# A change to a kernel

A Trainium2 kernel in Tile. Each change is traced through the code before it is run; then its result is given, and at the end why.

## The inputs

From the reference program:

~~~python
D_MODEL = 1024
BATCH = 1
SEQ = 128
DEPTH = 1
DEC_BATCH = 1
DEC_SEQ = 1024
PAST_LEN = 128
GRID_W = 64
MLA_HEADS = 8
Q_LORA = 384
KV_LORA = 256
QK_NOPE = 64
QK_ROPE = 32
V_DIM = 64
QK_SCALE = (QK_NOPE + QK_ROPE) ** -0.5
QBLK = 128
ROPE_BASE = 10000.0
HG_HEADS = 8
HG_DK = 64
HG_DV = 64
CHUNK = 16
D_FF = 2816
EPS = 1e-6
N_MOD = 9
MLA_W = MLA_HEADS * V_DIM
HG_KW = HG_HEADS * HG_DK
HG_W = HG_HEADS * HG_DV
IN_SPLITS = (Q_LORA, KV_LORA, QK_ROPE, HG_KW, HG_KW, HG_KW, HG_W, HG_W, D_MODEL, D_MODEL)
D_IN = Q_LORA + KV_LORA + QK_ROPE + 3 * HG_KW + 2 * HG_W + 2 * D_MODEL
kernel_name = "hybrid_mla_hgrn2_prefix_dit_step"
_drawn_inputs = setup_inputs
def setup_inputs(seed: int = 0) -> dict:
    key = jax.random.key(seed)
    ks = list(jax.random.split(key, 32))
    D = D_MODEL
    def nrm(shape, s=1.0):
        return s * jax.random.normal(ks.pop(), shape, jnp.float32)
    def gain(shape):
        return 1.0 + nrm(shape, 0.1)
    return {
        "x_prompt": nrm((BATCH, SEQ, D)),
        "x_sample": nrm((DEC_BATCH, DEC_SEQ, D)),
        "cache_ckv": nrm((DEC_BATCH, DEPTH, PAST_LEN, KV_LORA)),
        "cache_krope": nrm((DEC_BATCH, DEPTH, PAST_LEN, QK_ROPE)),
        "state_hgrn": nrm((DEC_BATCH, DEPTH, 2, HG_HEADS, HG_DK, HG_DV), 0.5),
        "c": nrm((DEC_BATCH, D)),
        "c_ctx": nrm((D,)),
        "w_ada": nrm((DEPTH, D, N_MOD * D), 0.5 * D ** -0.5),
        "b_ada": nrm((DEPTH, N_MOD * D), 0.01),
        "norm_g": gain((DEPTH, 3, D)),
        "ffn1_w1": nrm((DEPTH, D, D_FF), D ** -0.5),
        "ffn1_w3": nrm((DEPTH, D, D_FF), D ** -0.5),
        "ffn1_w2": nrm((DEPTH, D_FF, D), D_FF ** -0.5),
        "ffn2_w1": nrm((DEPTH, D, D_FF), D ** -0.5),
        "ffn2_w3": nrm((DEPTH, D, D_FF), D ** -0.5),
        "ffn2_w2": nrm((DEPTH, D_FF, D), D_FF ** -0.5),
        "w_in": nrm((DEPTH, D, D_IN), D ** -0.5),
        "q_norm_g": gain((DEPTH, Q_LORA)),
        "w_qb": nrm((DEPTH, Q_LORA, MLA_HEADS * (QK_NOPE + QK_ROPE)), Q_LORA ** -0.5),
        "kv_norm_g": gain((DEPTH, KV_LORA)),
        "w_kvb": nrm((DEPTH, KV_LORA, MLA_HEADS * (QK_NOPE + V_DIM)), KV_LORA ** -0.5),
        "w_up_attn": nrm((DEPTH, MLA_W, D), MLA_W ** -0.5),
        "hg_gamma": nrm((2, DEPTH + 1, HG_KW), 0.5),
        "hg_norm_g": gain((DEPTH, HG_DV)),
        "w_up_rec": nrm((DEPTH, HG_W, D), HG_W ** -0.5),
        "w_out": nrm((DEPTH, D, D), D ** -0.5),
        "final_g": gain((D,)),
    }
def setup_inputs(seed=0):
    import zlib
    import numpy as np
    out = dict(_drawn_inputs(seed))
    spreads = {}
    factors = {'cache_ckv': 8.0,
     'cache_krope': 8.0,
     'state_hgrn': 8.0,
     'b_ada': 2.716,
     'q_norm_g': 8.0,
     'w_qb': 2.747,
     'hg_norm_g': 5.551}
    for name, (base, spread) in spreads.items():
        noise = np.random.default_rng([zlib.crc32(name.encode()), seed]).standard_normal(out[name].shape)
        drawn = base * np.exp(spread * noise) if base else spread * noise
        out[name] = __import__('jax').numpy.asarray(drawn.astype(out[name].dtype))
    for name, factor in factors.items():
        out[name] = (out[name] * factor).astype(out[name].dtype)
    return out
~~~

## The kernel

This version passes the check below. Parts that the changes do not touch are left out, as marked.

~~~python
from contextlib import ExitStack
from functools import partial
from itertools import chain, islice
import concourse.bass as bass
import concourse.tile as tile
from concourse import mybir
from concourse.bass import ts
F32 = mybir.dt.float32
F32R = mybir.dt.float32r
BF16 = mybir.dt.bfloat16
U8 = mybir.dt.uint8
AF = mybir.ActivationFunctionType
# ... lines 13 to 16 left out
P = 128
D = 1024
KT = D // P
TL = 1024
TC = 128
T = TL + TC
# ... lines 23 to 27 left out
ORDER = (2, 0, 1)
# ... lines 29 to 35 left out
QW = T // 4
QUARTERS = [(q * QW, (q + 1) * QW) for q in range(4)]
QS = 3, 0, 1, 2
QORDER = [QUARTERS[q] for q in QS]
# ... lines 40 to 42 left out
GROUPS = (3, 2), (7, 3), (13, 3)
# ... lines 44 to 47 left out
    lo, hi = span(c)
# ... lines 49 to 56 left out
def drain(g, other):
    while True:
        try:
            next(g)
        except StopIteration as e:
            return e.value
        next(other, None)
def weave(gens):
    gens = list(gens)
    while gens:
        for g in list(gens):
            try:
                yield next(g)
            except StopIteration:
                gens.remove(g)
REC = (QUARTERS[1][0], QUARTERS[2][1])
class Trunk:
    def __init__(self, tc, a, o):
        self.tc, self.nc, self.a, self.o = tc, tc.nc, a, o
    def run(self):
        self.part, self.mode, self.chunks, self.bg = {}, "ffn1", ORDER, iter(())
        nc, tc, a = self.nc, self.tc, self.a
        with ExitStack() as st:
            self.cp = st.enter_context(tc.tile_pool(name="cp", bufs=1))
            self.wp = st.enter_context(tc.tile_pool(name="wp", bufs=1))
            self.tp = st.enter_context(tc.tile_pool(name="tp", bufs=27))
            self.dp = st.enter_context(tc.tile_pool(name="dp", bufs=1, space=DRAM))
            self.consts()
            self.xs = self.dp.tile([KT, P, T], F32, name="xs")
            self.modt = self.cp.tile([P, 9, KT, 2], F32, name="modt")
            self.gs = self.cp.tile([P, 3, KT, 2], F32, name="gs")
            with ExitStack() as s1:
# ... lines 89 to 95 stand in the diff
                self.ffn_pools(s1)
                self.merge()
                self.ffn_fast(1, 8, 3)
    def start(self):
        nc, a, pp, fp = self.nc, self.a, self.pp, self.fp
        pin = self.tc.keep_in_program_order
        sc = fp.tile([P, KT, 32], F32, name="sc")
        nc.vector.memset(sc, 0.0)
        pin(nc.scalar.activation(sc[:, :, 0:2], self.cc, AF.Silu))
        sel = fp.tile([P, 2, 2], F32, name="sel")
        iv = self.ident.rearrange("p (v h r) -> p v h r", v=2, h=2)
        nc.vector.tensor_add(sel, iv[:, :, 0, 0:2], iv[:, :, 1, 0:2])
        b1 = fp.tile([P, KT], F32, name="b1")
        nc.vector.tensor_scalar(b1, self.bada[:, 1], 1.0, None, ALU.add)
        raw = [self.wp.tile([P, KT, P], F32, tag="raw", bufs=2, name="raw") for _ in range(2)]
        self.x = [self.tt(F32, f"x{k}") for k in range(KT)]
        self.new_rs()
        self.alloc_b(0)
        wa = {}
        def load(what):
            for c in what:
                if c in "ab":
                    j = "ab".index(c)
                    pin(nc.sync.dma_start(raw[j], a["w13"][0, 0, j]))
                elif c == "w":
                    k = len(wa)
                    wa[k] = [self.wide("wada")[:, :D].rearrange("p (k n) -> p k n", k=KT) for _ in range(2)]
                    for v in range(2):
                        pin(nc.sync.dma_start(wa[k][v], a["w_a01"][k, v]))
                else:
                    k = int(c)
                    pin(nc.sync.dma_start(self.x[k][:, :T], a["xT"][k]))
# ... lines 128 to 156 left out
        def square(k, v, n):
            c = ts(v, n)
            sq = self.rs[:, c] if k == 0 else self.half("sq")[:, :n]
            pin(nc.scalar.activation(sq, self.x[k][:, c], AF.Square))
            return c, sq
        def add(c, sq):
            pin(nc.vector.tensor_add(self.rs[:, c], self.rs[:, c], sq))
        def unit(j, q, k):
            (wh, wl), (xh, xl), n = ws[j], self.B[q][k // 4], cols[q]
            term = wh[:, k], wl[:, k], xh[:, k % 4, :n], xl[:, k % 4, :n]
            self.mm3(ps[j, q], [term], start=k == 0, stop=k == KT - 1, pin=pin)
        var = {}
        def stat(c):
            p = pp.tile([P, CW], F32, tag="ps1", bufs=1, name="nps")
            pin(nc.tensor.matmul(p, self.ones, self.rs[:, ts(c, CW)], start=True, stop=True))
            var[c] = self.half("var")[:, :CW]
            pin(nc.scalar.copy(var[c], p))
        def root(c):
            r, v = self.rs[:, ts(c, CW)], var[c]
# ... lines 176 to 181 left out
        def next_raw(j):
            t = self.wp.tile([P, KT, P], F32, tag="raw", bufs=2, name="raw")
# ... lines 184 to 186 left out
        def gate(q):
            t = self.gated[q] = self.slim("sl")
            pin(nc.vector.tensor_mul(t, ps[0, q][:, :QW], self.rs[:, slice(*QUARTERS[q])]))
        self.lnexp()
        load("wa0wb1w2w")
        ws, homes = [], ("up", "dn", "up", "dn", "up", "dn", "st")
        cols = {q: QW + 2 * (q == QS[0]) for q in QS}
        units = [(j, q) for q in QS for j in range(2)][:7]
        ps = {u: self.bank(t, "ps", cols[u[1]]) for u, t in zip(units, homes)}
        vectors(0, sums(0))
        for k in range(KT):
# ... lines 198 to 203 left out
            sq = [square(k, c, CW) for c in ORDER] if last else [square(k, v, 2 * QW) for v in range(2)]
            if k and not last:
                row = sums(k + 1)
            if k:
                for v in sq:
                    add(*v)
            order = sorted(units) if k == 0 else units
            for n, (j, q) in enumerate(order):
# ... lines 212 to 218 left out
                if last and 2 < n < 6:
                    stat(ORDER[n - 3])
                    if n == 5:
                        w1 = self.hl(next_raw(0), [P, KT, P], nc.vector, pin)
                    root(ORDER[n - 3])
# ... lines 224 to 231 left out
        ps[1, QS[-1]] = self.bank("ps1", "ps")
# ... lines 233 to 236 left out
    def new_rs(self):
        self.rs = self.tt(F32, "rs")
    def tt(self, dt, name):
        return self.tp.tile([P, TW], dt, tag="T", name=name)
    def consts(self):
# ... lines 242 to 248 left out
        self.ones = cp.tile([P, P], F32, name="ones")
        nc.vector.memset(self.ones, 1.0 / D)
# ... lines 251 to 253 left out
        self.ng = self.vec[:, 72:96].rearrange("p (m k) -> p m k", m=3)
        self.fg = self.vec[:, 96:104]
        self.qg = self.vec[:, 104:107]
        self.kg = self.vec[:, 107:109]
        self.hg = self.vec[:, 109:110]
        g0, g1 = self.vec[:, 110:118], self.vec[:, 118:126]
        mx = cp.tile([P, 8], F32, name="lbmx")
        e0 = cp.tile([P, 8], F32, name="lbe0")
        e1 = cp.tile([P, 8], F32, name="lbe1")
        nc.vector.tensor_tensor(mx, g0, g1, ALU.max)
        nc.vector.tensor_sub(e0, g0, mx)
        nc.vector.tensor_sub(e1, g1, mx)
        nc.scalar.activation(e0, e0, AF.Exp)
        nc.scalar.activation(e1, e1, AF.Exp)
        nc.vector.tensor_add(mx, e0, e1)
        nc.vector.reciprocal(mx, mx)
        self.lb = cp.tile([P, 8], F32, name="lb")
        self.lb1 = cp.tile([P, 8], F32, name="lb1")
        nc.vector.tensor_mul(self.lb, e0, mx)
        nc.vector.tensor_scalar(self.lb1, self.lb, -1.0, 1.0, ALU.mult, ALU.add)
        nc.vector.tensor_scalar(self.lb, self.lb, LB_MIN, None, ALU.max)
    def ffn_pools(self, st):
        tc = self.tc
        self.st = "st", 1
        self.nt, self.hfb = (("hf", 3), 3) if self.mode == "ffn1" else (("sl", 4), 3)
        self.fp = st.enter_context(tc.tile_pool(name="fp", bufs=1, reuse_waits="tile"))
        self.pp = st.enter_context(tc.tile_pool(name="pp", bufs=1, space=PSUM, reuse_waits="tile"))
    def hl(self, raw, shape, eng=None, pin=lambda i: i, home=None):
        if home == "half":
            wh, wl = [[self.half(n, F32R)[:, : D // 2] for _ in range(2)] for n in ("wxh", "wxl")]
            for v in range(2):
                src = raw[:, 0, ts(v, D // 2)]
# ... lines 286 to 293 stand in the diff
                self.nc.vector.tensor_sub(wl[:, k], raw[:, k], wh[:, k])
            return wh, wl
        if home == "low":
            wh, wl = [self.wp.tile(shape, F32R, tag=t, bufs=3, name=t) for t in ("wh", "wl")]
            self.nc.scalar.copy(wh, raw)
            n = shape[1] // 2
            for v in range(2):
                k = ts(v, n)
                self.nc.vector.tensor_sub(wl[:, k], raw[:, k], wh[:, k])
            return wh, wl
        if home:
            wh, wl = [home(n)[:, :D].rearrange("p (o d) -> p o d", o=1) for n in ("wxh", "wxl")]
        else:
            wh = self.wp.tile(shape, F32R, tag="wh", bufs=3, name="wh")
            wl = self.wp.tile(shape, F32R, tag="wl", bufs=3, name="wl")
        pin(self.nc.scalar.copy(wh, raw))
        pin((eng or self.nc.gpsimd).tensor_sub(wl, raw, wh))
        return wh, wl
    def load_w(self, src, kt, m, pin=lambda i: i, home=None):
        raw = self.wp.tile([P, kt, m], F32, tag="raw", bufs=2, name="raw")
        pin(self.nc.sync.dma_start(raw, src))
        return self.hl(raw, [P, kt, m], None, pin, home)
    def ada_sum(self, ms, cb, w2, small):
        nc, a = self.nc, self.a
        HD = D // 2
        acc = small("adac")[:, : 32 * len(ms)].rearrange("p (m h k s) -> p m h k s", m=len(ms), h=2, k=KT)
        junk = small("junk").bitcast(BF16)[:, :HD]
        w2 = w2("wada")
        ws = [w2[:, :HD], w2[:, HD : 2 * HD]]
        units = [(h, i, k) for h in range(2) for i in range(len(ms)) for k in range(KT)]
        def load(n):
            h, i, k = units[n]
            nc.sync.dma_start(ws[n % 2], a["w_aT"][ms[i] - 2, k, :, ts(h, HD)])
        cs = None
        for n, (h, i, k) in enumerate(units):
# ... lines 329 to 340 left out
            for s in range(2):
                o = acc[:, i, h, k, s : s + 1]
# ... lines 343 to 347 left out
            if h and k == KT - 1:
                nc.vector.tensor_add(acc[:, i, 0], acc[:, i, 0], acc[:, i, 1])
                b = self.bada[:, ms[i]].unsqueeze(2).to_broadcast([P, KT, 2])
                nc.vector.tensor_tensor(self.modt[:, ms[i]], acc[:, i, 0], b, ALU.add)
# ... lines 352 to 362 left out
                self.ng[:, m // 3].unsqueeze(2).to_broadcast([P, KT, 2]),
                ALU.add,
                ALU.mult,
            )
    def alloc_h(self):
        hl = [(self.tt(F32R, f"xh{k}"), self.tt(F32R, f"xl{k}")) for k in range(KT)]
        self.xh, self.xl = zip(*hl)
    def behind(self, ins, *first):
        for f in first:
            self.tc.add_manual_dep(
                ins.ins,
                f.ins.name,
                mybir.DependencyInfo(mybir.DependencyClass.NoSync, mybir.DependencyReason.DATA),
                reason="function table",
            )
        return ins
    def lnexp(self):
        return self.tc.keep_in_program_order(self.nc.scalar.preload_act_table_set("natural_log_exp_and_others"))
    def rstd(self, r, ps, w=CW, out=None, pin=lambda i: i):
        nc = self.nc
        n = QW if self.mode == "ffn2" else CW
        if w > n:
            t = self.half("rt")[:, :w]
        else:
            t = self.fp.tile([P, n], F32, tag="hf", bufs=self.hfb, name="rt")[:, :w]
        pin(nc.scalar.activation(r, ps, AF.Ln, bias=self.epst))
        pin(nc.scalar.activation(r, r, AF.Exp, scale=-0.5))
        nc.vector.scalar_tensor_tensor(t, ps, EPS, r, ALU.add, ALU.mult)
        nc.vector.scalar_tensor_tensor(t, t, -0.5, r, ALU.mult, ALU.mult)
        nc.vector.scalar_tensor_tensor(r if out is None else out, t, 1.5, r, ALU.add, ALU.mult)
    def stat(self, c, k):
        nc = self.nc
# ... lines 395 to 407 stand in the diff
        cs = slice(lo, hi)
        rs = self.rs[:, cs]
        if self.mode != "mix":
            rs = self.bank("ps1", "rsp", hi - lo)
        last, tail = self.mode == "mix", i == 2 and c == QORDER[-1]
        if last:
            with self.tc.high_priority(offset=600):
                self.stat_end(c, rs)
        else:
            self.stat_end(c, rs)
        yield
        for k in range(KT):
            if tail:
                t = self.half("xn")[:, : hi - lo]
            else:
                t = self.fp.tile([P, hi - lo], F32, tag=self.nt[0], bufs=self.nt[1], name="xn")
            if last:
                for a, b, s in segs(c):
                    v, th, tl = t[:, a - lo : b - lo], self.xh[k][:, a:b], self.xl[k][:, a:b]
                    g, sh = self.gs[:, i, k, s : s + 1], self.modt[:, 3 * i, k, s : s + 1]
                    rv = rs[:, a - lo : b - lo]
                    nc.vector.scalar_tensor_tensor(v, self.x[k][:, a:b], g, rv, ALU.mult, ALU.mult)
                    nc.scalar.activation(th, v, AF.Identity, bias=sh)
                    nc.vector.scalar_tensor_tensor(tl, v, sh, th, ALU.add, ALU.subtract)
                yield
                continue
            nc.vector.tensor_mul(t, self.x[k][:, cs], rs)
            for a, b, s in segs(c):
                v = t[:, a - lo : b - lo]
                g, sh = self.gs[:, i, k, s : s + 1], self.modt[:, 3 * i, k, s : s + 1]
                nc.scalar.activation(v, v, AF.Identity, scale=g, bias=sh)
            if i == 2:
                q, r, j = self.place(c)
                nc.sync.dma_start(self.hd[r, k % 4][:, 2 * (k // 4) + j], t)
                th, tl = [v[:, k % 4] for v in self.B[q][k // 4]]
            else:
                th, tl = self.xh[k][:, cs], self.xl[k][:, cs]
            nc.scalar.copy(th, t)
            (nc.vector if tail else nc.gpsimd).tensor_sub(tl, t, th)
            yield
    def place(self, c):
        q = c[0] // QW
        r = int(q in PAIRS[1])
        return q, r, PAIRS[r].index(q)
    def stat_end(self, c, out=None):
        if c == self.chunks[0]:
            self.lnexp()
# ... lines 455 to 462 stand in the diff
            g = self.gs[:, 0, k, s : s + 1]
            xv = self.x[k][:, lo:hi]
            hv, lv = [t[:, k % 4, lo - q * QW : hi - q * QW] for t in self.B[q][k // 4]]
            pin(nc.scalar.activation(hv, xv, AF.Identity, scale=g))
            pin(nc.vector.scalar_tensor_tensor(lv, xv, g, hv, ALU.mult, ALU.subtract))
    def mm3(self, ps, terms, start=True, stop=True, pin=lambda i: i):
        nc = self.nc
        n = len(terms)
# ... lines 471 to 477 stand in the diff
            try:
                next(g)
            except StopIteration as e:
                return e.value
    def dense_g(self, w, c, tag, bufs, m=P):
        wh, wl = w
        ps = self.pp.tile([m, CW], F32, tag=tag, bufs=bufs, name=tag)
        cs = slice(c * CW, (c + 1) * CW)
        terms = [(wh[:, k], wl[:, k], self.xh[k][:, cs], self.xl[k][:, cs]) for k in range(KT)]
        self.mm3(ps, terms[:4], stop=False)
        yield
        self.mm3(ps, terms[4:], start=False)
        return ps
    def down(self, ws, hs, gm, c, m, tag="dn", bufs=3):
        nc = self.nc
        lo, hi = span(c)
        cs = slice(lo, hi)
        ps = self.pp.tile([P, hi - lo], F32, tag=tag, bufs=bufs, name=tag)
        self.mm3(ps, [(wh, wl, hh[:, cs], hl[:, cs]) for (wh, wl), (hh, hl) in zip(ws, hs)])
        for a, b, s in segs(c):
            nc.vector.scalar_tensor_tensor(
                self.x[m][:, a:b],
                ps[:, a - lo : b - lo],
                self.modt[:, gm, m, s : s + 1],
                self.x[m][:, a:b],
                ALU.mult,
                ALU.add,
            )
    def down_group(self, w2, fs, hs, gm, ws=None):
        ws = ws or [self.load_w(w2[f], 1, D) for f in fs]
        for m in range(KT):
            for c in self.chunks:
# ... lines 510 to 513 left out
    def down_last(self, w2, fs, hs, gm, nxt, early={}):
# ... lines 515 to 518 left out
        ws = [early.get(i) or self.load_w(w2[fs[i]], 1, D, home=spare if i == 3 else None) for i in o]
# ... lines 520 to 528 left out
        tail = iter(())
        for c in self.chunks:
            cs = slice(*span(c))
            for m in range(KT):
# ... lines 533 to 535 left out
                if m:
                    next(tail, None)
            for _ in tail:
                pass
            tail = self.norm(c, nxt)
        self.tail = tail
    def down_final(self, ws, hs, gm):
        nc, pin = self.nc, self.tc.keep_in_program_order
        self.lnexp()
        fin = iter(())
        for lo, hi in FINAL:
            n, first, last = hi - lo, (lo, hi) == FINAL[0], (lo, hi) == FINAL[-1]
            steps = (0, 0, 1, 0, 1, 2, 2, 0) if last else (0, 0, 1, 1, 2, 2, 2, 2)
            acc = self.rs[:, lo:hi]
# ... lines 550 to 557 left out
            for m in range(KT):
# ... lines 559 to 573 left out
                sq = self.half("sq")[:, :n] if m else acc
                pin(nc.scalar.activation(sq, xv, AF.Square))
                if last and m > 3:
                    pend.append(sq)
                    if m == 4:
                        stat = self.pp.tile([P, n], F32, tag="up", bufs=3, name="nps")
                        pin(nc.tensor.matmul(stat, self.ones, acc, start=True, stop=False))
                elif m:
                    pin((nc.gpsimd if first else nc.vector).tensor_add(acc, acc, sq))
                if m > 5 and pend:
                    pin(nc.tensor.matmul(stat, self.ones, pend.pop(0), start=False, stop=False))
# ... lines 585 to 587 left out
            if last:
                for i, sq in enumerate(pend):
                    pin(nc.tensor.matmul(stat, self.ones, sq, start=False, stop=i == len(pend) - 1))
                own = self.final(lo, hi, pin, stat)
                next(own)
                for _ in range(3):
                    next(fin)
                next(own)
                for _ in chain(fin, own):
# ... lines 597 to 599 left out
    def final(self, lo, hi, pin, ps=None):
        nc, n = self.nc, hi - lo
        r = self.rs[:, lo:hi]
        if ps is None:
            ps = self.pp.tile([P, n], F32, tag="st", bufs=1, name="nps")
            pin(nc.tensor.matmul(ps, self.ones, r, start=True, stop=True))
        pin(nc.scalar.activation(r, ps, AF.Ln, bias=self.epst))
        pin(nc.scalar.activation(r, r, AF.Exp, scale=-0.5))
# ... lines 608 to 625 left out
        nc.vector.memset(self.onesb, 0.0)
        nc.vector.memset(self.onesb[0:64, 0:64], 1.0 / 64)
        nc.vector.memset(self.onesb[64:128, 64:128], 1.0 / 64)
        self.onesq = cp.tile([P, P], F32, name="onesq")
        nc.vector.memset(self.onesq, 1.0 / 384)
        self.onesk = cp.tile([P, P], F32, name="onesk")
        nc.vector.memset(self.onesk, 1.0 / 256)
    def mixer(self):
        nc, tc = self.nc, self.tc
        dram = lambda n, sh: self.dp.tile(sh, F32, name=n)
        self.sg = dram("sgates", [2, KT, P, T])
        self.orec = dram("orec", [4, 2, P, T])
        self.oat = dram("oat", [4, P, T])
        self.ahead = dram("ahead", [KT, P, REC[1] - REC[0]])
        self.wrec = dram("wrec", [KT // 2, 2, P, KT * P])
        with ExitStack() as st:
            self.fp = st.enter_context(tc.tile_pool(name="hp", bufs=1, reuse_waits="tile"))
            self.pp = st.enter_context(tc.tile_pool(name="pp", bufs=1, space=PSUM, reuse_waits="tile"))
            self.st, self.nt, self.hfb = ("sm", 3), ("t", 3), 2
            self.hgrn()
        with ExitStack() as st:
            self.kp = self.fp = st.enter_context(tc.tile_pool(name="kp", bufs=1, reuse_waits="tile"))
            self.pp = st.enter_context(tc.tile_pool(name="pp", bufs=1, space=PSUM, reuse_waits="tile"))
            self.attn()
    def proj(self, w, c, m=P):
        return self.dense(w, c, "mm", self.mmb, m)
    def proj_g(self, w, c):
        return self.dense_g(w, c, "mm", self.mmb)
    def sigm(self, ps):
        s = self.fp.tile([P, CW], F32, tag="sg", bufs=3, name="sg")
        self.sigs.append(self.behind(self.nc.scalar.activation(s, ps, AF.Sigmoid), *self.roots[-6:]))
# ... lines 657 to 667 stand in the diff
                    fs[r, lo + o : hi + o], s[r], AF.Identity, scale=self.lb1[r, h : h + 1], bias=self.lb[r, h : h + 1]
                )
            out["nf"] = out.get("nf", 0) + 1
            yield
    def proj_q(self, i, out):
        q = out["q"] = self.tt(F32, "q")
        w = self.load_w(self.a["w_in"][i], KT, P, home="pieces" if i == 2 else "low")
        for c in ORDER:
            ps = yield from self.proj_g(w, c)
            s = self.sigm(ps)
            with self.tc.high_priority(offset=150):
                self.nc.vector.tensor_mul(q[:, c * CW : (c + 1) * CW], ps, s)
            out["nq"] = out.get("nq", 0) + 1
            yield
    def proj_v(self, i, out):
        nc = self.nc
        V = out["V"] = self.tt(F32, "V")
        w = self.load_w(self.a["w_in"][i], KT, P, home="pieces" if i == 3 else "low")
        for c in ORDER:
            ps = yield from self.proj_g(w, c)
            t = self.fp.tile([P, CW], F32, tag="t", bufs=3, name="t")
            nc.scalar.copy(t, ps)
            self.later.append(partial(self.turn_v, out, c, t))
            yield
    def turn_v(self, out, c, t):
        pt = self.pp.tile([P, CW], F32, tag="sm", bufs=3, name="vt")
        for j in range(3):
            self.nc.tensor.transpose(pt[:, ts(j, P)], t[:, ts(j, P)], self.ident)
        self.nc.scalar.copy(out["V"][:, c * CW : (c + 1) * CW], pt)
        out["nv"] = out.get("nv", 0) + 1
    def group(self, *steps):
        for s in steps:
            if s is not None:
                next(s, None)
        later, self.later = self.later, []
        for f in later:
            f()
    def norm_gate(self, pair):
# ... lines 706 to 708 left out
        sq = self.tt(F32, "osq")[:, :T]
        nc.scalar.activation(sq, oT[:, :T], AF.Square)
        held = pair["held"] = []
        def norm():
            table = self.behind(self.lnexp(), *self.sigs[-12:])
            for b in ORDER:
                self.rec_norm(b, oT, sq, table)
# ... lines 716 to 718 left out
        self.later.append(norm)
# ... lines 720 to 724 left out
    def proj_gate(self, i, p, pair):
# ... lines 726 to 728 left out
        oT, held = pair["o"], pair["held"]
        w = self.load_w(self.a["w_in"][i], KT, P, home="low")
        def put(cs, s):
            nc.gpsimd.tensor_mul(s, oT[:, cs], s)
            hi = self.fp.tile([P, CW], F32R, tag="t", bufs=3, name="ohi")
            nc.scalar.copy(hi, s)
            lo = s.bitcast(F32R)
            nc.gpsimd.tensor_sub(lo, s, hi)
            for v, t in enumerate((hi, lo)):
                nc.sync.dma_start(self.orec[p, v][:, cs], t.bitcast(F32))
        for c in ORDER:
            ps = yield from self.proj_g(w, c)
            s = self.sigm(ps)
            with self.tc.high_priority(offset=150):
                nc.vector.tensor_mul(s, ps, s)
            f = partial(put, slice(c * CW, (c + 1) * CW), s)
            if "normed" in pair:
                f()
            else:
                held.append(f)
            yield
    def proj_sg(self, j):
        w = self.load_w(self.a["w_in"][20 + j], KT, P, home="low")
        for c in ORDER:
            s = self.sigm((yield from self.proj_g(w, c)))
            self.nc.sync.dma_start(self.sg[j // KT, j % KT][:, c * CW : (c + 1) * CW], s)
            yield
    def hgrn(self):
        nc, pin = self.nc, self.tc.keep_in_program_order
        self.mmb = 2
        for tag, n in (("lv", 3), ("sm", 3), ("mm", 2)):
            self.pp.tile([P, 512], F32, tag=tag, bufs=n, name=tag)
        f32 = lambda n, sh: self.fp.tile(sh, F32, name=n)
        A, B = slice(0, 64), slice(64, P)
        self.kr = {m: f32(f"kr{m}", [P, CW]) for m in (8, 16, 32, 64)}
# ... lines 764 to 770 stand in the diff
        def feed(h):
            p = h // 2
            r = [self.proj_f(5 * p + h % 2, h, heads[h])]
            if h % 2 == 0:
                r += [self.proj_q(5 * p + 2, pairs[p]), self.proj_v(5 * p + 3, pairs[p])]
            return r
        def scan_of(h):
            p = h // 2
            if h % 2 == 0:
                pairs[p]["o"] = self.tt(F32, "oT")
            d = heads[h]
            d["pair"] = pairs[p]
            d["h"], d["QP"], d["As"] = h, self.tt(F32, "QP"), {}
            d["Gall"] = self.fp.tile([P, 9], F32, tag="Gall", bufs=2, name="Gall")
            return d
        def work_of(h):
            p = h // 2
            work = feed(h + 1) if h + 1 < H else []
            if h and h % 2 == 0:
                work = work + [sgs.pop(), self.beside(sgs.pop(), pairs[p - 1])]
                work += [self.proj_gate(5 * p - 1, p - 1, pairs[p - 1])]
            while len(work) < 4 - (h == 3) + (h == H - 1):
                work.append(sgs.pop())
# ... lines 794 to 801 stand in the diff
                    pin(nc.vector.memset(t[:, :, 3:4], 1.0))
                d = scan_of(0)
                pre = self.scan_pre(d, ORDER[0])
            if i == 13:
                for t in self.A1 + [self.A2] + list(self.kr.values()):
                    pin(nc.vector.memset(t, 0.0))
            next(pre, None)
        for _ in pre:
            pass
        self.group()
        work = chain.from_iterable(map(work_of, range(H)))
        old = cur = out = last = None
        for p in range(H * NCH + 1):
            h, n = divmod(p, NCH)
            old, cur, pre = cur, None, iter(())
            if h < H:
                cur = self.scan_lev(d, ORDER[n])
            if p + 1 < H * NCH:
                h1, n1 = divmod(p + 1, NCH)
                while min(heads[h1].get("nf", 0), pairs[h1 // 2].get("nq", 0)) <= n1:
                    next(work)
                if n1 == 0:
                    last, d = d, scan_of(h1)
                pre = self.scan_pre(d, ORDER[n1])
            def slots(k):
                for _ in range(k):
                    next(work, None)
                    next(pre, None)
            self.group(old, cur)
            slots(3)
            self.group(old, cur, old, out)
            slots(2 + p % 2)
# ... lines 834 to 851 left out
    def split_up(self, p):
        nc = self.nc
        raw = self.wp.tile([P, KT, P], F32, tag="raw", bufs=2, name="raw")
        for i in range(2):
            nc.sync.dma_start(raw[:, 4 * i : 4 * i + 4], self.a["w_up"][2 * p + i][:, 4:8])
        for i, w in enumerate(self.hl(raw, [P, KT, P], home="low")):
            nc.sync.dma_start(self.wrec[p, i], w.rearrange("p k m -> p (k m)").bitcast(F32))
    def load_up(self, p):
        r = []
        for i, tag in enumerate(("wh", "wl")):
            w = self.wp.tile([P, KT, P], F32R, tag=tag, bufs=3, name=tag)
# ... lines 863 to 865 left out
    def tmp(self, n, bufs=1, sh=(P, CW)):
        return self.fp.tile(list(sh), F32, tag=n, bufs=bufs, name=n)
    def scan_pre(self, d, b):
        nc = self.nc
        fs, q, QP, hh = d["f"], d["pair"]["q"], d["QP"], d["h"] % 2
        A, B = slice(0, 64), slice(64, P)
        c0 = b * CW
        X, Y = self.XY
# ... lines 874 to 907 left out
        bc = lambda t, m: t.unsqueeze(2).to_broadcast([t.shape[0], t.shape[1], m])
# ... lines 909 to 913 left out
    def scan_lev(self, d, b):
        nc = self.nc
        QP, hh, Gall = d["QP"], d["h"] % 2, d["Gall"]
        A, B = slice(0, 64), slice(64, P)
        c0 = b * CW
        tmp = self.tmp
        if b == ORDER[0]:
            d["dS"] = self.fp.tile([P, 9, 64], F32, tag="dS", bufs=2, name="dS")
            S = d["S"] = self.fp.tile([P, 8, 64], F32, tag="S", bufs=2, name="S")
# ... lines 923 to 925 left out
        A1, A2 = self.A1[self.cnt % 2], self.A2
        self.cnt += 1
        Kb, Qb, KE, Tm = d["pre"]
        Af = d["As"][b] = tmp("Af", 6, (P, 3, P))
        bc = lambda t, m: t.unsqueeze(2).to_broadcast([t.shape[0], t.shape[1], m])
# ... lines 931 to 944 left out
        for dst, mi, (_, ps) in zip((A1, A2), (0, 1), pair):
# ... lines 946 to 993 left out
        assert d["pair"]["nv"] > ORDER.index(b)
# ... lines 995 to 1000 left out
    def scan_out(self, d):
        nc = self.nc
        h, V, QP, Gall, S, dS = d["h"], d["pair"]["V"], d["QP"], d["Gall"], d["S"], d["dS"]
        A, B = slice(0, 64), slice(64, P)
# ... lines 1005 to 1026 left out
    def rec_norm(self, c, oT, sq, table):
        nc = self.nc
        cs = slice(c * CW, (c + 1) * CW)
        ps = self.pp.tile([P, CW], F32, tag="sm", bufs=3, name="ops")
        nc.tensor.matmul(ps, self.onesb, sq[:, cs], start=True, stop=True)
        self.rstd(sq[:, cs], ps, pin=lambda i: self.roots.append(self.behind(i, table)))
        nc.vector.scalar_tensor_tensor(oT[:, cs], oT[:, cs], self.hg, sq[:, cs], ALU.mult, ALU.mult)
    def attn(self):
# ... lines 1035 to 1038 left out
        self.behind(self.lnexp(), *self.sigs[-12:])
# ... lines 1040 to 1044 left out
        with tc.tile_pool(name="np", bufs=1, reuse_waits="tile") as self.fp:
# ... lines 1046 to 1068 left out
            def put_q(i, c, t):
                cs = slice(c * CW, (c + 1) * CW)
                nc.scalar.copy(qn[i][0][:, cs], t)
                eng = nc.vector if c == ORDER[-1] else nc.gpsimd
# ... lines 1073 to 1096 left out
            for i, _ in enumerate(self.keys(0, ck, ckc, KT_[0:2], ktc[0:2], kv[0], ("mm", 3))):
# ... lines 1098 to 1100 left out
        with tc.tile_pool(name="ap", bufs=1, reuse_waits="tile") as self.fp:
            self.heads(qn, ck, ckc, KT_, ktc, rope, kv[1], sums)
    def heads(self, qn, ck, ckc, KT_, ktc, rope, w0, sums):
# ... lines 1104 to 1121 left out
        mm = "mm", 3
        q0, q1 = [self.queries(h, qn, rope, Q[h], qc, mm) for h in range(2)]
# ... lines 1124 to 1162 left out
    def normed(self, i0, n, ones, gain, put):
        nc = self.nc
        ws = [self.load_w(self.a["w_in"][i0 + i], KT, P) for i in range(n)]
        def unit(c):
            tt = self.fp.tile([P, T], F32, tag="nt", bufs=2, name="nt")
            sq = self.fp.tile([P, 2, CW], F32, tag="nsq", bufs=2, name="nsq")
            for i in range(n):
# ... lines 1170 to 1172 left out
                nc.scalar.activation(sq[:, min(i, 1)], ps, AF.Square)
                if i:
                    nc.gpsimd.tensor_add(sq[:, 0], sq[:, 0], sq[:, 1])
            yield
            ps = self.pp.tile([P, CW], F32, tag="mx", bufs=2, name="nps")
            nc.tensor.matmul(ps, ones, sq[:, 0], start=True, stop=True)
            r = sq[:, 1]
            self.rstd(r, ps)
# ... lines 1181 to 1185 left out
        return [unit(c) for c in ORDER]
    def rope_key(self, rope, krs, krf, ktc):
        nc = self.nc
        A, R = slice(0, 64), slice(64, 96)
        raw = self.wp.tile([P, KT, 64], F32, tag="raw", bufs=2, name="raw")
        nc.sync.dma_start(raw, self.a["w_kr"])
        w = self.wp.tile([P, KT, P], F32R, tag="wh", bufs=3, name="wh")
        nc.scalar.copy(w[:, :, :64], raw)
        nc.gpsimd.tensor_sub(w[:, :, 64:], raw, w[:, :, :64])
        def unit(c):
            t = self.fp.tile([64, CW], F32, tag="krt", bufs=1, name="krt")
            cs = slice(c * CW, (c + 1) * CW)
            ps = self.pp.tile([P, CW], F32, tag="mm", bufs=self.mmb, name="mm")
            for k in range(KT):
                for i, x in enumerate((self.xh, self.xl)):
# ... lines 1201 to 1217 left out
        return [unit(c) for c in ORDER]
    def rec_half(self):
        nc, (lo, hi) = self.nc, REC
# ... lines 1221 to 1271 left out
    def load_up_all(self, m):
        nc, pin = self.nc, self.tc.keep_in_program_order
        wh, wl = [self.wp.tile([P, KT, P], F32R, tag=t, bufs=3, name=t) for t in ("wh", "wl")]
        raw = self.wp.tile([P, 4, P], F32, tag="raw", bufs=2, name="raw")
# ... lines 1276 to 1290 left out
    def load_kv(self, src):
        raw = self.wp.tile([P, 2, P], F32, tag="raw", bufs=2, name="raw")
        self.nc.sync.dma_start(raw, src)
        return raw, *self.hl(raw, [P, 2, P])
    def load_kv0(self):
        nc, a = self.nc, self.a
        kv = "p (v k m) -> p v k m"
        raw = self.wp.tile([P, 512], F32, tag="raw", bufs=2, name="rkv").rearrange(kv, v=2, k=2)
        for v, n in enumerate(("w_kn", "w_v")):
            nc.sync.dma_start(raw[:, v], a[n][0])
        t = self.wp.tile([P, 1024], F32R, tag="raw", bufs=2, name="wkv")
        wh, wl = [t[:, ts(i, 512)].rearrange(kv, v=2, k=2) for i in range(2)]
# ... lines 1303 to 1307 left out
        raw, wh, wl = w or self.load_kv(self.a["w_v"][p])
        Vc = self.fp.tile([P, P], F32, tag="vc", bufs=2, name="vc")
        ps = self.pp.tile([P, P], F32, tag=tag[0], bufs=tag[1], name="vps")
# ... lines 1311 to 1330 left out
        raw, wh, wl = w or self.load_kv(self.a["w_kn"][p])
# ... lines 1332 to 1341 left out
        ps = self.pp.tile([P, P], F32, tag=tag[0], bufs=tag[1], name="kps")
# ... lines 1343 to 1347 left out
    def queries(self, h, qn, rope, q, qcs, tag=("mx", 2)):
        nc = self.nc
        A, R = slice(0, 64), slice(64, 96)
        w = self.load_w(self.a["w_qb"][h], 3, P)
# ... lines 1352 to 1359 left out
        for c in ORDER:
# ... lines 1361 to 1397 left out
    def av(self):
# ... lines 1399 to 1402 left out
        wh, wl = v[:, 64 * o : 64 * o + P], v[:, 192 + 64 * o : 192 + 64 * o + P]
        nc.tensor.matmul(po, wh, eh, start=(t == 0), stop=False)
        nc.tensor.matmul(po, wl, eh, start=False, stop=False)
        nc.tensor.matmul(po, wh, el, start=False, stop=(t == 8))
        if t < 8:
            return
        A, B = (slice(0, 64), slice(64, P)) if o == 0 else (slice(64, P), slice(0, 64))
# ... lines 1410 to 1417 left out
    def block(self, h, j, q, kt, V):
# ... lines 1419 to 1423 left out
        for t in range(9):
            ks = ts(t, P)
            ps = self.pp.tile([P, 512], F32, tag="mm", bufs=self.mmb, name="sps")
# ... lines 1427 to 1443 left out
        ps = self.pp.tile([P, P], F32, tag="tr", bufs=1, name="sps")
        nc.tensor.matmul(ps, qc, ktc, start=True, stop=True)
# ... lines 1446 to 1448 left out
        nc.vector.tensor_reduce(nm, ps, AX.X, ALU.max, negate=True)
        nc.scalar.activation(Pt, ps, AF.Exp, bias=nm, accum_out=sums)
# ... lines 1451 to 1468 left out
    def bank(self, tag, name, n=QW):
        return self.pp.tile([P, n], F32, tag=tag, bufs=3 if tag in ("up", "dn") else 1, name=name)
    def merge(self):
# ... lines 1472 to 1475 left out
        pin = self.tc.keep_in_program_order
# ... lines 1477 to 1492 left out
        def up(m):
# ... lines 1494 to 1497 left out
            for n, c in enumerate(QORDER if m else first):
# ... lines 1499 to 1508 left out
                for i in (1, 0):
                    if i and mu:
                        ps = mu
                    else:
                        ps = self.bank("up", "ups")
# ... lines 1514 to 1523 left out
        for m in range(KT):
            if m % 2 and m < KT - 1 and len(pend) > 1:
                homes = None, partial(self.tt, F32R)
                ws = [self.load_w(wo[f], 1, D, home=home) for (f, _), home in zip(pend, homes)]
            elif m == KT - 1:
                early = {i: self.load_w(wo[pend[i][0]], 1, D, home=homes[i]) for i in range(2)}
            pend.append((m, up(m)))
# ... lines 1531 to 1536 left out
        self.chunks = ORDER
# ... lines 1538 to 1543 left out
    def whole(self):
        nc = self.nc
        for k in range(KT):
            t = self.wide("hx")
            nc.vector.tensor_mul(t, self.x[k][:, :T], self.rs[:, :T])
# ... lines 1549 to 1566 left out
    def sums(self):
        nc = self.nc
        self.X = [{}, {}]
        for r, (q0, q1) in enumerate(PAIRS):
            new = lambda n: self.wide(n, F32R) if r else self.tt(F32R, n)
            X = self.X[r]
# ... lines 1573 to 1583 left out
        for n, (r, k) in enumerate(steps):
            X = self.X[r]
            B = [v[:, j * QW : (j + 1) * QW] for v in t for j in range(2)]
# ... lines 1587 to 1604 left out
    def plain_block(self, l, f, ws, after):
# ... lines 1606 to 1611 left out
        for j, q in order:
# ... lines 1613 to 1616 left out
            else:
                ps = self.bank("up", "ps", n)
                for h in range(2):
                    xh, xl = self.B[q][h]
                    terms = [(wh[:, 4 * h + k], wl[:, 4 * h + k], xh[:, k, :n], xl[:, k, :n]) for k in range(4)]
# ... lines 1622 to 1629 left out
            if j == 0:
# ... lines 1631 to 1633 left out
                else:
                    if not early:
                        nc.vector.tensor_mul(s[q], ps[:, :QW], self.rs[:, slice(*QUARTERS[q])])
# ... lines 1637 to 1641 left out
            else:
                if l:
                    nc.vector.tensor_mul(s[q], ps, s[q])
                else:
                    t = self.fp.tile([P, CW], F32, tag="hf", bufs=self.hfb, name="hf")[:, :QW]
                    nc.vector.tensor_mul(t, ps[:, :QW], self.rs[:, slice(*QUARTERS[q])])
# ... lines 1648 to 1655 left out
    def fast_ops(self, l, fs):
        nc = self.nc
        raws, n = [None, None], 0
        def load(f, i):
            t = raws[i] = self.wp.tile([P, 2, 512], F32, tag="raw", bufs=2, name="raw")
# ... lines 1661 to 1666 left out
        for j, f in enumerate(fs):
# ... lines 1668 to 1675 left out
            for i in PRODUCTS:
# ... lines 1677 to 1680 left out
                t = self.wp.tile([P, 2, 512], F32R, tag=("wh", "wl")[n % 2], bufs=3, name="wo")
# ... lines 1682 to 1688 left out
    def fast_block(self, f, r):
# ... lines 1690 to 1694 left out
        tags = {1: "up", 6: ("st", "ps1")[r], 7: "dn", 5: ("up", "dn")[r]}
        banks = {}
        for i in PRODUCTS:
            wh, wl = yield
            home = {2: 1, 4: 7, 3: 5}.get(i, i)
            if home == i:
                banks[i] = self.bank(tags[i], f"b{i}")
            ps = banks[home]
            xh, xl = X[i]
            for k in range(4):
                for v, (w, x) in enumerate(((wh, xh), (wh, xl), (wl, xh))):
                    first = home == i and k == 0 and v == 0
                    last = k == 3 and v == 2
                    nc.tensor.matmul(ps, w[:, k], x[:, k, :QW], start=first, stop=last, skip_group_check=home != i)
# ... lines 1709 to 1772 left out
    def down_ops(self, w2):
# ... lines 1774 to 1778 left out
        def load(u, key):
# ... lines 1780 to 1783 left out
            own = g == len(GROUPS) - 1 and m > 0
            part = lambda t, h: t[:, : h * n * P].rearrange("p (h k d) -> p h k d", h=h, k=n)
            if key in (1, 5, 3):
                if own:
                    return
                t = part(self.fp.tile([P, CW], F32, tag="hf", bufs=self.hfb, name="wq"), 1)[:, 0]
# ... lines 1790 to 1795 left out
            elif key == 6:
                t = part(self.wp.tile([P, 1024], F32, tag="raw", bufs=2, name="raw"), 2)
                for v, kind in enumerate((2, 0)):
                    src = rows_of(f, n, 0, 4 * v + m)
                    if not own:
# ... lines 1801 to 1803 left out
            else:
                t = part(self.wide("wr"), 2)
# ... lines 1806 to 1811 left out
        for u, (g, n, m) in enumerate(units):
# ... lines 1813 to 1828 left out
            for i in PRODUCTS:
# ... lines 1830 to 1832 left out
                t = self.wp.tile([P, 2, 512], F32R, tag=("wh", "wl")[c % 2], bufs=3, name="wd")
# ... lines 1834 to 1863 left out
    def down_sweep(self, g, m, X, ops, made, gm, S, after):
# ... lines 1865 to 1878 left out
        for i in PRODUCTS:
            wh, wl = made.pop(0)
            for r, (q0, q1) in enumerate(PAIRS):
                home = {2: 1, 4: 7, 3: 5}.get(i, i)
                if home == i:
                    banks[i, r] = self.bank({1: "up", 6: ("st", "ps1")[r], 7: "dn", 5: ("up", "dn")[r]}[i], f"d{i}")
                ps = banks[home, r]
                for k in range(n):
                    x = X[i][k]
                    for v, (w, xv) in enumerate(((wh, x[:, 0, r]), (wh, x[:, 1, r]), (wl, x[:, 0, r]))):
                        start, stop = home == i and k == 0 and v == 0, k == n - 1 and v == 2
                        nc.tensor.matmul(ps, w[:, k], xv, start=start, stop=stop, skip_group_check=home != i)
# ... lines 1891 to 1909 left out
    def down_fast(self, w2, X, xg, ops, made, load_x, load_h, split_h, gm, nxt):
        S = [self.tt(F32, "su")[:, :T].rearrange("p (m n) -> p m n", m=4) for _ in range(2)]
# ... lines 1912 to 1914 left out
        for g, (f, n) in enumerate(GROUPS):
            new = {} if g else X
            last = g == len(GROUPS) - 1
            for m in range(KT // 2):
# ... lines 1919 to 1925 left out
                def after():
# ... lines 1927 to 1937 left out
                    elif last:
                        for _ in range((0, 0, 1, 2, 1, 1, 1)[k]):
                            self.folds.pop(0)()
                        if m == KT // 2 - 1:
# ... lines 1942 to 1945 left out
                            if k in (0, 2):
                                ws.append(self.load_w(w2[k // 2], 1, D, home=partial(self.tt, F32R)))
# ... lines 1948 to 1951 left out
            X = new
# ... lines 1953 to 1962 left out
    def ffn_fast(self, l, gm, nxt):
# ... lines 1964 to 1973 left out
        for f in range(plain):
            ws = self.pre[f] if l == 0 and f < 2 else [
                self.load_w(self.a["w13"][l, f, j], KT, P, home="low" if l and f else None) for j in range(2)
            ]
            if f == 2 - l:
                for _ in steps if l == 0 else self.tail:
# ... lines 1980 to 1984 left out
            def after():
                nonlocal n
                if l and f == 0:
                    next(self.tail, None)
# ... lines 1989 to 2031 left out
        def load_w2(f):
            return self.load_w(w2[f], 1, D, home=spare if f % 2 else None)
# ... lines 2034 to 2082 left out
        if l == 0:
            self.mixer_consts()
            self.bg = self.ada_sum((6, 7), lambda: self.bank("up", "cb", D // 2), partial(self.tt, F32), self.slim)
# ... lines 2086 to 2098 left out
def layout(inp):
    import numpy as np
    f = lambda n: np.asarray(inp[n])
    tiles = lambda w: np.ascontiguousarray(
        w.reshape(w.shape[0] // P, P, -1, P).transpose(2, 1, 0, 3)
# ... lines 2104 to 2129 left out
    wi = f("w_in")[0]
    o = np.cumsum([0, 384, 256, 32, 512, 512, 512, 512, 512, 1024, 1024])
    qc, kvc, kr, hq, hff, hfb, hi, hgt, ga, gr = [wi[:, o[i] : o[i + 1]] for i in range(10)]
# ... lines 2133 to 2138 left out
    a["w_in"] = tiles(np.concatenate(ws + [ga, gr, qc, kvc], 1))
# ... lines 2140 to 2173 left out
    same = lambda b: s // b == t // b
# ... lines 2175 to 2183 left out
def kernel(**inputs):
    import numpy as np
    import concourse.bacc as _bacc
    from concourse.bass_utils import run_bass_kernel_spmd
    nc = _bacc.Bacc("TRN2", target_bir_lowering=False, num_devices=1, dynamic_dma_scratch_size=1024)
    arrays = layout(inputs)
    a = {
        n: nc.dram_tensor(f"in_{n}", v.shape, mybir.dt.from_np(v.dtype), kind="ExternalInput").ap()
# ... lines 2192 to 2207 left out
~~~

## The check

Each version is built for the chip and then run in the instruction-level simulator with its race detector on. The run must end, and the outputs must be finite and agree with the reference within bounds. A version can fail by a data race, a semaphore race, a deadlock, NaN or inf, wrong values, a read of memory that it has not written, or a refusal by the build. The simulator fills memory that was never written with NaN and refuses most reads of bytes that still belong to an earlier tile. Tile gives a tile its slot at its first write; tiles of one tag take their slots in the order in which the code first writes them, while other ready work may be reordered; a deadlock over slots is found when the kernel is built.

## Change 1, to the kernel above

~~~diff
--- before.py
+++ after.py
@@ -89,7 +89,7 @@
                 self.ffn_pools(s1)
                 self.start()
                 self.ffn_fast(0, 2, 1)
-            self.mode = "mix"
+            self.mode, self.roots = "mix", []
             self.mixer()
             with ExitStack() as s1:
                 self.mode = "ffn2"
@@ -286,8 +286,11 @@
                 self.nc.scalar.copy(wh[v], src)
                 self.nc.gpsimd.tensor_sub(wl[v], src, wh[v])
             return wh, wl
-        if home == "pieces":
-            wh, wl = [self.wp.tile(shape, F32R, tag=t, bufs=3, name=t) for t in ("wh", "wl")]
+        if home in ("pieces", "own"):
+            if home == "own":
+                wh, wl = [self.tt(F32R, n)[:, : KT * P].rearrange("p (k m) -> p k m", k=KT) for n in ("fh", "fl")]
+            else:
+                wh, wl = [self.wp.tile(shape, F32R, tag=t, bufs=3, name=t) for t in ("wh", "wl")]
             for v in range(2):
                 k = slice(4 * v, 4 * v + 4)
                 self.nc.scalar.copy(wh[:, k], raw[:, k])
@@ -395,13 +398,14 @@
         lo, hi = span(c)
         cs, n = slice(lo, hi), hi - lo
         sq = self.fp.tile([P, n], F32, tag="hf", bufs=self.hfb, name="sq")
-        nc.scalar.activation(sq, self.x[k][:, cs], AF.Square)
-        if k == 0:
-            self.part[c] = self.bank("up", "acc", n)
-            nc.vector.tensor_copy(self.part[c], sq)
-        else:
-            acc = self.part[c]
-            nc.vector.tensor_add(self.rs[:, cs] if k == KT - 1 else acc, acc, sq)
+        with self.tc.high_priority(offset=200 * (c == ORDER[-1])):
+            nc.scalar.activation(sq, self.x[k][:, cs], AF.Square)
+            if k == 0:
+                self.part[c] = self.bank("up", "acc", n)
+                nc.vector.tensor_copy(self.part[c], sq)
+            else:
+                acc = self.part[c]
+                nc.vector.tensor_add(self.rs[:, cs] if k == KT - 1 else acc, acc, sq)
     def norm(self, c, i):
         nc = self.nc
         lo, hi = span(c)
@@ -455,8 +459,12 @@
         lo, hi = span(c)
         ps = self.pp.tile([P, hi - lo], F32, tag=self.st[0], bufs=self.st[1], name="nps")
         rs = self.rs[:, lo:hi]
-        self.nc.tensor.matmul(ps, self.ones, rs, start=True, stop=True)
-        self.rstd(rs, ps, hi - lo, out)
+        mm = self.nc.tensor.matmul(ps, self.ones, rs, start=True, stop=True)
+        if self.mode == "mix":
+            self.behind(mm, self.last_mm)
+            self.rstd(rs, ps, hi - lo, out, pin=lambda i: self.roots.append(i))
+        else:
+            self.rstd(rs, ps, hi - lo, out)
     def split(self, q, k, pin):
         nc = self.nc
         for lo, hi, s in segs(QUARTERS[q]):
@@ -471,7 +479,8 @@
         for i, (wh, wl, xh, xl) in enumerate(terms):
             pin(nc.tensor.matmul(ps, wh, xh, start=start and i == 0, stop=False))
             pin(nc.tensor.matmul(ps, wh, xl, start=False, stop=False))
-            pin(nc.tensor.matmul(ps, wl, xh, start=False, stop=stop and i == n - 1))
+            self.last_mm = nc.tensor.matmul(ps, wl, xh, start=False, stop=stop and i == n - 1)
+            pin(self.last_mm)
     def dense(self, w, c, tag, bufs, m=P):
         g = self.dense_g(w, c, tag, bufs, m)
         while True:
@@ -657,11 +666,14 @@
         return s
     def proj_f(self, i, h, out):
         nc = self.nc
+        w = self.load_w(self.a["w_in"][i], KT, P, home="own" if h == 0 else "low")
         fs = out["f"] = self.tt(F32, "fs")
         nc.vector.memset(fs[64:P, 0:1], 1.0)
-        w = self.load_w(self.a["w_in"][i], KT, P, home="pieces" if h == 0 else "low")
         for c in ORDER:
-            s = self.sigm((yield from self.proj_g(w, c)))
+            ps = yield from self.proj_g(w, c)
+            if h == 0 and c == ORDER[0]:
+                next(self.tail)
+            s = self.sigm(ps)
             lo, hi = c * CW, (c + 1) * CW
             for r, o in ((slice(0, 64), 0), (slice(64, P), 1)):
                 nc.scalar.activation(
@@ -764,7 +776,7 @@
         self.XY = [f32(n, [P, 48, 8]) for n in "XY"]
         self.A1 = [f32(f"A1_{i}", [P, 3, G]) for i in range(2)]
         self.A2 = f32("A2", [P, 3, G])
-        self.cnt, self.later, self.sigs, self.roots = 0, [], [], []
+        self.cnt, self.later, self.sigs = 0, [], []
         heads = [{} for _ in range(H)]
         pairs = [{} for _ in range(4)]
         sgs = [self.proj_sg(j) for j in range(2 * KT)]
@@ -794,8 +806,8 @@
             return chain(*work)
         pre = iter(())
         for i, _ in enumerate(weave(feed(0))):
-            if i < 12:
-                next(self.tail, None)
+            if 2 < i < 11:
+                next(self.tail)
             if i == 11:
                 assert next(self.tail, 1)
                 for t in self.XY:
~~~

### Trace

1. The hunks in diff order.
 - `run`: `self.roots = []` is created together with `self.mode = "mix"`, before `mixer()`.
 - `hl`: a home `"own"` takes `fh`, `fl` from `tt` (pool `tp`, tag `T`, 27 slots) instead of `wp` tags `wh`/`wl`.
 - `stat`: the same three operations, under `high_priority(offset=200 * (c == ORDER[-1]))`.
 - `stat_end`: in mode `mix` the statistics matmul gets a NoSync edge behind `self.last_mm`, and the Ln and Exp of `rstd` enter `self.roots`.
 - `mm3`: stores its last matmul in `self.last_mm`.
 - `proj_f`: the weight load precedes the `fs` memset; head 0 uses `"own"`; head 0 at chunk `ORDER[0]` runs `next(self.tail)` before `sigm`.
 - `hgrn`: no longer resets `roots`; the weave loop advances the tail for `2 < i < 11`, with no default.

2. Does the tail have the right number of steps? `norm` yields once after `stat_end`, then once per k in `range(KT)`: 1 + 8 = 9. `down_last` ends with `tail = self.norm(c, nxt)` and `self.tail = tail`, and the printed lines do not start it there. One `next` comes from `proj_f` and i = 3..10 gives eight: nine. At i = 11, `assert next(self.tail, 1)` resumes the generator after its ninth yield; it ends and the default 1 passes the assert. No bare `next` meets a finished generator.

3. Which call is first? `weave(feed(0))` rotates over `proj_f`, `proj_q`, `proj_v`. `dense_g` yields after its first four terms, and each projection yields again after a chunk. So i = 0, 1, 2 are the first halves for chunk 2. On the pull that gives i = 3, `proj_f` emits its second half and returns `ps`; then `next(self.tail)` emits `stat_end`; then `sigm`. The loop body at i = 3 emits k = 0, and i = 10 emits k = 7. The `proj_f` first half of chunk 1 is produced at i = 12. Does every read of `xh`/`xl` chunk 1 follow its write in program order? Yes: rounds i = 0..5 use chunk 2, i = 6..11 chunk 0, and i = 12 onward chunk 1, after k = 7.

4. Names. `self.roots` exists before the tail starts, because the generator body runs only inside `hgrn`, and `self.mode` is already `"mix"` then. `self.last_mm` exists since the first `mm3`. At the tail's start it is the final `wl` product of `proj_f` chunk 2. In `rstd` the results of `pin(...)` are unused, so a lambda returning None is harmless. `self.sigs` is set in `hgrn` before the weave.

5. Is there a cycle through the new edges? The statistics matmul waits for `proj_f`'s second half of chunk 2, which reads weights and `xh`/`xl` chunk 2, none of them produced by this tail. Ln and Exp follow the statistics; the first sigmoid is put behind them by `*self.roots[-6:]`, which holds two entries. Ln and Exp of this chunk have no edge on a sigmoid, and `lnexp` is not called because chunk 1 is not `self.chunks[0]`. The edges run one way.

6. Tag `mm` has two slots. First writes come in the order f, q, v for chunk 2, and v's needs f's bank released by f's sigmoid. The sigmoid now needs f second half, statistics matmul, Ln, Exp. Could PE be stuck with v's first half in front of f's second half? `dense_g` calls `mm3` without a pin, so those matmuls are not held in program order. Only the first write of the third `mm` tile waits for a slot, while f's second half uses a bank that already exists. The statistics matmul uses tag `sm` with three slots, and the `rt` tile tag `hf` with two. None waits for v. The chain drains.

7. Tag `T`. Held before head 0: 8 x, 1 rs, 16 `xh`/`xl` = 25. First writes now go `fh` (26), `fl` (27), `fs` (28, must wait), then `q`, `QP` and `V`. Does the release that `fs` needs depend on `fs`? x[0] loses its reader in tail step k = 0, which needs `rs`, a `t` tile and the existing `xh[0]`. That step hangs from the statistics, hence from f's second half with `fh`, `fl`, and neither touches `fs`. The sigmoid writes an `sg` tile (three slots), not `fs`; only the later Identity writes need `fs`. So `fs` takes the slot of x[0], and x[1] and the rest serve `q`, `QP` and `V`. Earlier FFN tiles of the tag are released by FFN work, which cannot wait for `fh`. Whether some FFN tile is held longer stands in lines left out.

8. Tag `t`, three slots. Tail steps k = 0, 1 precede v's `t` for chunk 2 (written at i = 5), which stays until `turn_v`, run by `self.group()` after the weave. Steps k = 2..7 rotate through the other two. Then v's tiles for chunks 0 and 1 come at i = 11 and i = 17, with the last tail tile already finished: three held, three slots. The `turn_v` calls need `V`, which gets an x slot after step 7's releases. No later `t` first write is needed to free an earlier one here.

9. `"own"` operands: each is a `T` tile sliced to KT * P = 1024 columns, within the T = 1152 columns that x uses, and viewed as `p k m` with k = 8. The loop writes k 0..3 and 4..7, so all of `wh[:, k]` is written, as F32R, by `nc.scalar.copy` and the subtraction. Nothing reads columns from 1024 on. `raw` has two slots, with f first and v third; f's raw frees after the split into `fh`, `fl`, which have slots. Pool space does not grow.

10. The moved load puts weights before the `fs` memset. The memset still precedes the Identity writes of `fs` in program order. The new PE edge joins two matmuls of one engine; MATMULs start and complete in program order by the Trainium skill's TensorE page, so it needs no semaphore. Ln/Exp and sigmoids likewise sit on ScalarE, a strict FIFO there. Data dependencies keep their own tracking.

11. `stat` keeps its operands; the offset is 200 for chunk 1 and 0 otherwise, and a tuple c compares unequal. Priority does not override dependencies or the first-write order of `up` and `hf`, so the sum for chunk 1 still accumulates k = 0..7 into `self.part[c]` and then `self.rs`. A `high_priority` of 0 is a builder matter; no printed line shows it refused.

12. Weighing. The arithmetic is unchanged: same products, same statistics, same normalisation, weights merely held elsewhere. The riskiest new access is the first write of `fs` as the 28th `T` tile, a possible slot deadlock; it closes because step k = 0 reads x[0] for the last printed time and needs nothing from `fs`. Next comes the sigmoid gate under two `mm` banks, closed by the unpinned second half. The forecast is a pass, with the remaining doubt on the slot accounting in lines left out.

Verdict before the run: it passes the check (chance of passing: 82 in 100).

### Result

The version passed the check. It also gave the right result on a Trainium2 chip.

## Why change 1 passed

A near version deadlocked:

~~~text
DeadlockException: Deadlock detected!
Tile fl_9120 (needed by I-9122, InstTensorTensor from kernel.py::297) is waiting for a slot of tag 'T' of pool 'tp' (bufs=27); all of that tag's slots are held by fh_9119, fs_9115, rs_8495, x0_6297, x1_6299, x2_6335, x3_6337, x4_6339, x5_6341, x6_6343, x7_6345, xh0_8524, xh1_8526, xh2_8528, xh3_8530, xh4_8532, xh5_8534, xh6_8536, xh7_8538, xl0_8525, xl1_8527, xl2_8529, xl3_8531, xl4_8533, xl5_8535, xl6_8537, xl7_8539.
Tile mm_9169 (needed by I-9170, InstMatmult from kernel.py::480) is waiting for a slot of tag 'mm' (without tag= or offset=, a tile's tag is its name) of pool 'pp' (bufs=2); all of that tag's slots are held by mm_9125, mm_9147.
[cut]
~~~

From that version to this one:

~~~diff
--- before.py
+++ after.py
@@ -667,7 +667,7 @@
     def proj_f(self, i, h, out):
         nc = self.nc
+        w = self.load_w(self.a["w_in"][i], KT, P, home="own" if h == 0 else "low")
         fs = out["f"] = self.tt(F32, "fs")
         nc.vector.memset(fs[64:P, 0:1], 1.0)
-        w = self.load_w(self.a["w_in"][i], KT, P, home="own" if h == 0 else "low")
         for c in ORDER:
             ps = yield from self.proj_g(w, c)
~~~

Tag `T` has 27 slots. When the mixer starts, 25 are held: x0 to x7, `rs`, and the sixteen `xh`/`xl` tiles. Two remain. In the passing version `load_w(..., home="own")` comes first, so `fh` and `fl` take them and `fs` is the tile that waits.

That wait can end. The first projection of head 0 on chunk `ORDER[0]` needs only `fh`, `fl` and chunk 2 of `xh`/`xl`. It lets the statistics matmul, Ln and Exp run, then the tail steps, whose step for k = 0 makes the last printed read of x0. x0's slot then goes to `fs`, which nothing in that chain needs.

In the near version `fs = out["f"] = self.tt(F32, "fs")` and its memset preceded the load. The message lists `fs_9115` and `fh_9119` among the 27 holders and `fl_9120` waiting at the `tensor_sub`. Without `fl` the `wl` products cannot finish. `self.last_mm` is one of them, and `self.behind(mm, self.last_mm)` puts the statistics behind it, so the tail that would release the x tiles never runs. The `mm` wait in the message is likely a consequence: both banks stay held.

The deciding rule, slot at first write in code order, is Tile's; the message's holder list agrees with it.

The trace in hindsight. The forecast was right. Step 7 decided it: 25 held, `fh` and `fl` as 26 and 27, `fs` waiting on x0, whose release needs nothing from `fs`. Step 6 covered the `mm` banks.

Step 8 is right in program order but loose where it says "with the last tail tile already finished": k = 7 is emitted at i = 10, before v's tile at i = 11, and emission is not completion. Its count stands, because a v tile that is ready early only waits for a tail tile, and no tail step needs that v tile.

Step 7's doubt about FFN tiles left out is settled by the near message, whose holders include none.

To carry over. When a change moves weights into a tag that is almost full, count the slots at each first write in code order, and check that the tile left waiting is not needed by the work that frees the next slot.
